# A change to a kernel

A Trainium2 kernel in Tile for eight cores. Each change is traced through the code before it is run; then its result is given, and at the end why.

## The inputs

From the reference program:

~~~python
D_MODEL = 1024
BATCH = 1
SEQ = 512
DEPTH = 1
D_MIX = D_MODEL
MOBA_HEADS = 8
MOBA_HEAD_DIM = 64
D_MOBA = MOBA_HEADS * MOBA_HEAD_DIM
GMLP_GROUPS = 8
GMLP_GROUP_DIM = 64
D_GMLP = GMLP_GROUPS * GMLP_GROUP_DIM
D_IN_PROJ = 3 * D_MOBA + 2 * D_GMLP
MOBA_BLOCK = 256
MOBA_TOPK = 3
Q_CHUNK = 128
GMLP_CHUNK = 128
NUM_BUCKETS = 32
REL_MAX_DISTANCE = 128
D_FF = -(-(8 * D_MODEL) // (3 * 256)) * 256
EPS = 1e-6
NEG = -1e9
kernel_name = 'hybrid_moba_chunked_gmlp_block'
_drawn_inputs = setup_float32
def setup_float32(seed: int = 0) -> dict:
    key = jax.random.key(0)
    ks = jax.random.split(key, 16)
    def nrm(k, shape, scale):
        return jax.random.normal(k, shape, jnp.float32) * scale
    return {
        'x': nrm(ks[0], (BATCH, SEQ, D_MODEL), 1.0),
        'rel_bias': nrm(ks[1], (NUM_BUCKETS, MOBA_HEADS), 0.3),
        'norm_mix': 1.0 + nrm(ks[2], (DEPTH, D_MODEL), 0.05),
        'w_in': nrm(ks[3], (DEPTH, D_MODEL, D_IN_PROJ), D_MODEL ** -0.5),
        'gmlp_ln_g': 1.0 + nrm(ks[4], (DEPTH, D_GMLP), 0.05),
        'gmlp_ln_b': nrm(ks[5], (DEPTH, D_GMLP), 0.02),
        'w_spatial': nrm(ks[6], (DEPTH, GMLP_GROUPS, GMLP_CHUNK, GMLP_CHUNK), GMLP_CHUNK ** -0.5),
        'b_spatial': 1.0 + nrm(ks[7], (DEPTH, GMLP_GROUPS, GMLP_CHUNK), 0.1),
        'out_norm_b': 1.0 + nrm(ks[8], (DEPTH, D_MOBA), 0.05),
        'out_norm_a': 1.0 + nrm(ks[9], (DEPTH, D_GMLP), 0.05),
        'w_out': nrm(ks[10], (DEPTH, D_MIX, D_MODEL), D_MIX ** -0.5),
        'norm_ffn': 1.0 + nrm(ks[11], (DEPTH, D_MODEL), 0.05),
        'w_gate': nrm(ks[12], (DEPTH, D_MODEL, D_FF), D_MODEL ** -0.5),
        'w_up': nrm(ks[13], (DEPTH, D_MODEL, D_FF), D_MODEL ** -0.5),
        'w_down': nrm(ks[14], (DEPTH, D_FF, D_MODEL), D_FF ** -0.5),
        'norm_final': 1.0 + nrm(ks[15], (D_MODEL,), 0.05),
    }
def setup_float32(seed=0):
    import zlib
    import numpy as np
    out = dict(_drawn_inputs(seed))
    spreads = {}
    factors = {'gmlp_ln_g': 3.917, 'gmlp_ln_b': 21.745}
    for name, (base, spread) in spreads.items():
        noise = np.random.default_rng([zlib.crc32(name.encode()), seed]).standard_normal(out[name].shape)
        drawn = base * np.exp(spread * noise) if base else spread * noise
        out[name] = __import__('jax').numpy.asarray(drawn.astype(out[name].dtype))
    for name, factor in factors.items():
        out[name] = (out[name] * factor).astype(out[name].dtype)
    return out
def setup_inputs():
    return {k: jnp.asarray(v).astype(jnp.bfloat16) for k, v in setup_float32(0).items()}
~~~

## The kernel

This version passes the check below.

~~~python
import math
from contextlib import ExitStack
import ml_dtypes
import numpy as np
import concourse.bass as bass
from concourse import mybir
from concourse.kernels.custom_comms.mesh import (
    tile_mesh_allgather_device,
    tile_mesh_alltoall_device,
)
ALU = mybir.AluOpType
ACT = mybir.ActivationFunctionType
AX = mybir.AxisListType
BF = mybir.dt.bfloat16
F32 = mybir.dt.float32
GROUPS = [list(range(8))]
ALL = ("core_a", "core_b", "hbm")
EPS = 1e-6
NEG = -1e9
def input_shard_spec():
    return {
        "rel_bias": (None, ALL),
        "gmlp_ln_g": (None, ALL),
        "gmlp_ln_b": (None, ALL),
        "w_spatial": (None, ALL, None, None),
        "b_spatial": (None, ALL, None),
        "w_gate": (None, None, ALL),
        "w_up": (None, None, ALL),
        "w_down": (None, ALL, None),
    }
def bucket_onehot():
    w = np.arange(640)
    dist = 511 - w
    n = np.maximum(dist, 0)
    nf = np.maximum(n, 16).astype(np.float32)
    large = 16 + (
        np.log(nf / np.float32(16)) / np.float32(math.log(128 / 16)) * np.float32(16)
    ).astype(np.int32)
    bucket = np.where(n < 16, n, np.minimum(large, 31))
    oh = np.zeros((33, 640), np.float32)
    oh[bucket, w] = 1.0
    oh[:, dist < 0] = 0.0
    oh[32, dist < 0] = NEG
    return oh.astype(ml_dtypes.bfloat16)
def const_bf16():
    c = np.zeros((128, 386), np.float32)
    p = np.arange(128)
    c[p, p] = 1.0
    c[p, 128 + 127 - p] = 1.0
    c[:, 256:384] = p[None, :] >= p[:, None]
    c[:64, 384] = 1.0 / 512
    c[64:, 385] = 1.0 / 512
    return c.astype(ml_dtypes.bfloat16)
def const_f32():
    p = np.arange(128)
    c = np.zeros((128, 160), np.float32)
    c[:, :128] = (p[:, None] % 32 == p[None, :] % 32) / 1024.0
    c[:, 128:] = (p[:, None] % 32 == np.arange(32)[None, :]) / 4.0
    return c
MT = [(0, 128), (128, 128), (256, 96)]
EXPSET = "exp_and_others"
def kernel(tc, ins, outs):
    nc = tc.nc
    out = outs[0]
    x = ins["x"][0]
    onehot_d = nc.inline_tensor(bucket_onehot(), name="bucket_onehot")
    cbf_d = nc.inline_tensor(const_bf16(), name="const_bf")
    cf_d = nc.inline_tensor(const_f32(), name="const_f")
    E = mybir.EngineType
    with ExitStack() as es:
        sb = es.enter_context(tc.sbuf_pool(name="sb", bufs=1))
        pp = es.enter_context(tc.psum_pool(name="pp", bufs=7))
        ps1 = es.enter_context(tc.psum_pool(name="ps1", bufs=1))
        es.enter_context(
            tc.manual_schedule(engines={E.PE, E.Activation, E.DVE, E.SP})
        )
        misc = ps1.tile([128, 512], F32, name="misc")
        def T(shape, dt, name):
            return sb.tile(shape, dt, name=name)
        def bank(name):
            return pp.tile([128, 512], F32, name=name, tag="bank")
        def small(name):
            return misc[:, 0:256]
        def mm(o, l, r, start=True, stop=True, **kw):
            nc.tensor.matmul(o, l, r, start=start, stop=stop, **kw)
        q2 = nc.scalar
        gq = nc.gpsimd
        xt = [T([128, 1024], BF, f"xt{i}") for i in range(4)]
        w_sb = T([128, 8, 320], BF, "w_sb")
        wv = ins["w_in"][0].rearrange("(k p) (c h j) -> p k c h j", p=128, c=5, h=8)
        def load_x(i):
            return (q2 if i < 2 else nc.sync).dma_start(out=xt[i][:], in_=x[128 * i : 128 * i + 128, :])
        load_x(0)
        cbf = T([128, 386], BF, "cbf")
        q2.dma_start(out=cbf[:, 0:128], in_=cbf_d[:, 0:128])
        load_x(1)
        nc.scalar.preload_act_table(ACT.Gelu_apprx_tanh)
        ident, anti, triu = cbf[:, 0:128], cbf[:, 128:256], cbf[:, 256:384]
        sel = cbf[:, 384:386]
        grows = T([8, 128], BF, "grows")
        gq.dma_start(out=grows[:], in_=ins["norm_mix"][0].rearrange("(k p) -> k p", p=128))
        tblc = T([33, 1], BF, "tblc")
        oh = T([33, 640], BF, "oh")
        gq.dma_start(out=tblc[0:32, :], in_=ins["rel_bias"][:, :])
        pid = nc.sync.partition_id()
        nc.sync.dma_start(out=oh[:], in_=onehot_d[:, :])
        def load_w(slot, c):
            nc.sync.dma_start(
                out=w_sb[:, :, 64 * slot : 64 * slot + 64],
                in_=wv[:, :, c, bass.ds(pid, 1), :].rearrange("p k o j -> p k (o j)"),
            )
        xr = [T([128, 256], BF, f"xr{h}") for h in range(2)]
        late = []
        def load_after(d, ins, reason):
            tc.add_manual_dep(
                d.ins, ins.name,
                mybir.DependencyInfo(mybir.DependencyClass.Sync, mybir.DependencyReason.DATA),
                reason=reason,
            )
        def load_late(o, i, ins_before=None):
            d = nc.sync.dma_start(out=o, in_=i)
            late.append(d.ins)
            depth = 4 if len(late) < 8 else 3
            if ins_before is not None:
                load_after(d, ins_before, "the exchange goes first")
            elif len(late) > depth:
                load_after(d, late[-1 - depth], "bound the loads in flight")
        rb = T([128, 5], BF, "rb")
        toep = T([128, 512], BF, "toep")
        dr = es.enter_context(tc.tile_pool(name="dr", bufs=1, space=bass.MemoryType.DRAM))
        rb_d = dr.tile([1, 640], BF, name="rb_d")
        def store_bias():
            nc.sync.dma_start(out=rb_d[:].rearrange("o (b p) -> p (o b)", p=128), in_=rb[:])
        def load_toep():
            src = rb_d[:]
            nc.sync.dma_start(out=toep[:], in_=bass.AP(src.tensor, src.offset, [[1, 128], [1, 512]]))
        growf = T([8, 128], BF, "growf")
        gfT = T([128, 8], F32, "gfT")
        gfin = T([128, 256], BF, "gfin")
        wo = T([128, 8, 1024], BF, "wo")
        wov = ins["w_out"][0].rearrange("(h r d) n -> h d r n", h=2, r=8)
        wg = T([128, 8, 352], BF, "wg")
        wu = T([128, 8, 352], BF, "wu")
        wd = T([128, 3, 1024], BF, "wd")
        def load_xr_piece(h, j):
            nc.sync.dma_start(
                out=xr[h][32 * j : 32 * j + 32, :],
                in_=x[bass.ds(pid * 32 + 256 * h, 32), 256 * j : 256 * j + 256],
            )
        def load_gain_piece(t, src, j):
            nc.sync.dma_start(
                out=t[32 * j : 32 * j + 32, :],
                in_=src[256 * j : 256 * j + 256].unsqueeze(0).broadcast_to([32, 256]),
            )
        def load_wo(n0, n1, ins_before=None):
            for n in range(n0, n1):
                r0, p = 2 * (n // 2), slice(64 * (n % 2), 64 * (n % 2) + 64)
                load_late(wo[p, r0 : r0 + 2, :], wov[n % 2, :, r0 : r0 + 2, :], ins_before)
                if n == 0:
                    load_small(1)
                elif 2 <= n < 4:
                    load_xr_piece(0, n - 2)
                elif n == 7:
                    load_xr_piece(0, 2)
                    load_xr_piece(0, 3)
        def load_ffn():
            load_small(len(small_loads))
            for k0 in range(0, 8, 4):
                for t, nm in ((wg, "w_gate"), (wu, "w_up")):
                    load_late(
                        t[:, k0 : k0 + 4, :],
                        ins[nm][0].rearrange("(k p) n -> p k n", p=128)[:, k0 : k0 + 4, :],
                    )
        identf = T([128, 128], F32, "identf")
        def load_last(ins_before):
            for m, (o, sz) in enumerate(MT):
                d = nc.sync.dma_start(out=wd[0:sz, m, :], in_=ins["w_down"][0, o : o + sz, :])
                if m == 0:
                    load_after(d, ins_before, "the exchange goes first")
                load_xr_piece(1, m)
            load_xr_piece(1, 3)
            for j in range(4):
                load_gain_piece(gfin, ins["norm_final"], j)
        wsp = T([128, 128], BF, "wsp")
        lnb = T([2, 64], BF, "lnb")
        rsb = T([2, 2, 128], BF, "rsb")
        nc.vector.memset(lnb[:], 1.0)
        lng = T([128, 64], BF, "lng")
        growo = T([8, 128], BF, "growo")
        cf = T([128, 160], F32, "cf")
        pair, selt = cf[:, 0:128], cf[:, 128:160]
        small_loads = [
            (cbf[:, 128:386], cbf_d[:, 128:386]),
            (wsp[:], ins["w_spatial"][0, 0]),
            (lng[:], ins["gmlp_ln_g"][0:1, :].broadcast_to([128, 64])),
            (cf[:], cf_d[:, :]),
        ]
        def load_rows():
            for o, i in (
                (growf[:], ins["norm_ffn"][0].rearrange("(k p) -> k p", p=128)),
                (growo[:, 0:64], ins["out_norm_b"][0].rearrange("(k p) -> k p", p=64)),
                (growo[:, 64:128], ins["out_norm_a"][0].rearrange("(k p) -> k p", p=64)),
            ):
                load_after(gq.dma_start(out=o, in_=i), pool_ins[-1], "the normalization goes first")
        def load_small(n):
            for _ in range(n):
                o, i = small_loads.pop(0)
                nc.sync.dma_start(out=o, in_=i)
        for o, i in (
            (lnb[0:1, :], ins["gmlp_ln_b"][0:1, :]),
            (rsb[1:2], ins["b_spatial"][0].unsqueeze(1).broadcast_to([1, 2, 128])),
        ):
            first = gq.dma_start(out=o, in_=i)
        for stream in ("s0", "s1", "y0", "y1", "h000", "h002", "h010", "h100", "h102", "h110", "z00", "z01", "z10", "z110", "z111", "o00", "o02", "o10", "o11", "o12", "o13"):
            tc.hold_ready_signals(GROUPS, first.ins, stream=stream)
        zero = T([128, 256], BF, "zero")
        nc.vector.memset(zero[:], 0.0)
        nhalf = T([128, 2], F32, "nhalf")
        nc.vector.memset(nhalf[:], -0.5)
        epst = T([128, 1], F32, "epst")
        nc.vector.memset(epst[:], EPS)
        onec = T([128, 1], BF, "onec")
        nc.vector.memset(onec[:], 1.0)
        ones = T([128, 128], BF, "ones")
        nc.vector.memset(ones[:], 1.0)
        nc.vector.memset(tblc[32:33, :], 1.0)
        v_sb = T([128, 4, 64], BF, "v_sb")
        def warm(n):
            ps = bank("warm")
            for _ in range(n):
                mm(ps[0:1, 0:256], zero[:, 0:1], zero[:])
        pool_ins = []
        def rsqrt_pool(name, src, n):
            t = T([128, n], F32, f"{name}_t")
            nc.vector.tensor_scalar(t[:], src, EPS, None, ALU.add)
            r = T([128, n], F32, f"{name}_r")
            pool_ins.append(nc.gpsimd.tensor_tensor(r[:], t[:], nhalf[:, 0:n], ALU.pow).ins)
            return r
        kT = T([64, 512], BF, "kT")
        gT = T([128, 8], F32, "gT")
        goT = T([128, 8], F32, "goT")
        st = [
            {"ms": T([128, 4], F32, f"ms{h}")} for h in range(2)
        ]
        def rel_bias_mm():
            bps = st[0]["bps"] = bank("bias")
            for b in range(5):
                mm(bps[:, b : b + 1], oh[:, 128 * b : 128 * b + 128], tblc[:])
        def mix_gain_mm():
            mm(misc[:, 8:16], grows[:], ident[0:8, 0:8])
        def bias_gain_out():
            nc.vector.tensor_copy(rb[:], misc[:, 0:5])
            nc.vector.tensor_copy(gT[:], misc[:, 8:16])
        def sq_act(i, part=None):
            w = 1024 if part is None else 512
            o = 0 if part is None else 512 * part
            junk = T([128, w], BF, f"junka{i}{part or 0}")
            st[i // 2]["sq_ins"] = nc.scalar.activation(
                junk[:], xt[i][:, o : o + w], ACT.Square, scale=1.0 / 32,
                accum_out=st[i // 2]["ms"][:, 2 * (part or 0) + i % 2 : 2 * (part or 0) + i % 2 + 1],
            ).ins
        def sq_dve(i, part):
            junk = T([128, 512], BF, f"junkb{i}{part}")
            o = 512 * part
            nc.vector.scalar_tensor_tensor(
                junk[:], xt[i][:, o : o + 512], 1.0 / 1024, xt[i][:, o : o + 512], ALU.mult, ALU.mult,
                accum_out=st[i // 2]["ms"][:, 2 * part + i % 2 : 2 * part + i % 2 + 1],
            )
        def x_rstd(h):
            s = st[h]
            s["rs"] = T([128, 2], F32, f"rs{h}")
            me = s["me"] = T([128, 2], F32, f"me{h}")
            if h == 0:
                nc.vector.tensor_scalar(me[:], s["ms"][:, 0:2], EPS, None, ALU.add)
            else:
                nc.vector.scalar_tensor_tensor(me[:], s["ms"][:, 0:2], EPS, s["ms"][:, 2:4], ALU.add, ALU.add)
            nc.gpsimd.tensor_tensor(s["rs"][:], me[:], nhalf[:], ALU.pow)
        def x_diag(h, cs=(0, 1)):
            s = st[h]
            if 0 in cs:
                s["dg"] = T([128, 2, 128], BF, f"dg{h}")
            for c in cs:
                nc.vector.tensor_scalar(
                    s["dg"][:, c, :], ident, s["rs"][:, c : c + 1], None, ALU.mult
                )
        def x_bcast(h):
            s = st[h]
            s["ps_rbc"] = bank(f"ps_rbc{h}")
            for c in range(2):
                mm(s["ps_rbc"][:, 128 * c : 128 * c + 128], ones[:], s["dg"][:, c, :])
        def x_bcast_out(h):
            s = st[h]
            s["rbc"] = T([128, 256], BF, f"rbc{h}")
            nc.scalar.copy(s["rbc"][:], s["ps_rbc"][:, 0:256])
        def transposes(h, c, khs=(0, 1)):
            if c == 0:
                st[h]["hT"] = T([128, 8, 256], BF, f"hT{h}")
            for kh in khs:
                ps = st[h][f"ps_t{c}{kh}"] = bank(f"ps_t{h}{c}{kh}")
                for k in range(4):
                    kk = 4 * kh + k
                    mm(ps[:, 128 * k : 128 * k + 128], xt[2 * h + c][:, 128 * kk : 128 * kk + 128], ident)
        def transposes_out(h, c, kh, on_act):
            hT = st[h]["hT"]
            psv = st[h][f"ps_t{c}{kh}"][:].rearrange("p (k t) -> p k t", k=4)
            if on_act:
                for k in range(4):
                    kk = 4 * kh + k
                    nc.scalar.activation(
                        hT[:, kk, 128 * c : 128 * c + 128], psv[:, k, :], ACT.Copy, scale=gT[:, kk : kk + 1]
                    )
            else:
                st[h]["hT_ins"] = nc.vector.tensor_tensor(
                    hT[:, 4 * kh : 4 * kh + 4, 128 * c : 128 * c + 128], psv,
                    gT[:, 4 * kh : 4 * kh + 4].unsqueeze(2).broadcast_to([128, 4, 128]), ALU.mult,
                ).ins
        def proj_tok(h, name, o, fill=None):
            hT = st[h]["hT"]
            ps = bank(f"ps_{name}{h}")
            for c in range(2):
                for k in range(8):
                    if k % 4 == 0 and fill:
                        fill(2 * c + k // 4)
                    mm(ps[:, 64 * c : 64 * c + 64], hT[:, k, 128 * c : 128 * c + 128], w_sb[:, k, o : o + 64],
                       k == 0, k == 7)
            st[h]["ps_" + name] = ps
        def proj_u(h, k0=0, k1=8):
            hT = st[h]["hT"]
            if k0 == 0:
                st[h]["ps_u"] = bank(f"ps_u{h}")
            for k in range(k0, k1):
                mm(st[h]["ps_u"][64:128, 0:256], w_sb[:, k, 128:192], hT[:, k, :], k == 0, k == 7,
                   tile_position=(0, 64))
        def proj_qk(h, k0=0, k1=8):
            hT = st[h]["hT"]
            if k0 == 0:
                st[h]["ps_qk"] = bank(f"ps_qk{h}")
            for k in range(k0, k1):
                mm(st[h]["ps_qk"][:, 0:256], w_sb[:, k, 0:128], hT[:, k, :], k == 0, k == 7)
        def ln_stats(h):
            s = st[h]
            gz2 = T([128, 2, 64], F32, f"gz2{h}")
            for c in range(2):
                if h == 0:
                    d = nc.vector.scalar_tensor_tensor(
                        gz2[:, c, :], s["gz"][:, c, :], 1.0 / 512, s["gz"][:, c, :], ALU.mult, ALU.mult,
                        accum_out=s["stt"][:, 2 + c : 3 + c],
                    )
                else:
                    d = nc.scalar.activation(
                        gz2[:, c, :], s["gz"][:, c, :], ACT.Square, scale=math.sqrt(1.0 / 512),
                        accum_out=s["stt"][:, 2 + c : 3 + c],
                    )
                if c == 0:
                    s["gz2_ins"] = d.ins
            sta = s["sta"] = T([128, 8, 4], F32, f"lnsta{h}")
            tile_mesh_allgather_device(
                tc, sta[:], s["stt"][:], "R p f -> S p R f", replica_groups=GROUPS, stream=f"s{h}"
            )
        def z_out(h):
            s = st[h]
            s["gz"] = T([128, 2, 64], F32, f"gz{h}")
            s["stt"] = T([128, 4], F32, f"lnst{h}")
            for c in range(2):
                nc.scalar.activation(
                    s["gz"][:, c, :], s["ps_z"][:, 64 * c : 64 * c + 64], ACT.Gelu_apprx_tanh,
                    scale=s["rs"][:, c : c + 1], accum_out=s["stt"][:, c : c + 1],
                )
        def u_scale(h):
            s = st[h]
            s["us"] = T([128, 256], F32, f"us{h}")
            nc.vector.tensor_tensor(
                s["us"][64:128, :], s["ps_u"][64:128, 0:256], s["rbc"][64:128, :], ALU.mult
            )
        def u_out(h):
            s = st[h]
            s["uT"] = T([128, 256], BF, f"uT{h}")
            nc.scalar.activation(s["uT"][64:128, :], s["us"][64:128, :], ACT.Gelu_apprx_tanh)
        GC = math.sqrt(2 / math.pi)
        GQ = math.sqrt(0.044715)
        class gelu_tanh_z:
            def __init__(self, h):
                self.s = st[h]
                self.x = self.s["ps_z"][:, 0:128]
                self.t = T([128, 128], F32, f"gezt{h}")
                self.k = T([128, 4], F32, f"gezk{h}")
                s = self.s
                s["gz"] = T([128, 2, 64], F32, f"gz{h}")
                s["stt"] = T([128, 4], F32, f"lnst{h}")
                s["eps"] = T([128, 2], F32, f"lneps{h}")
            def scales(self):
                s = self.s
                nc.vector.tensor_scalar(self.k[:, 0:2], s["rs"][:], GQ, None, ALU.mult)
                nc.vector.tensor_scalar(self.k[:, 2:4], s["rs"][:], GC, None, ALU.mult)
            def a(self):
                for c in range(2):
                    o = slice(64 * c, 64 * c + 64)
                    nc.scalar.activation(self.t[:, o], self.x[:, o], ACT.Square, scale=self.k[:, c : c + 1])
            def b(self):
                s = self.s
                nc.vector.scalar_tensor_tensor(self.t[:], self.t[:], 1.0, self.x, ALU.add, ALU.mult)
                nc.vector.tensor_scalar(s["eps"][:], s["me"][:], 4 * EPS, None, ALU.mult)
            def c(self):
                for c in range(2):
                    o = slice(64 * c, 64 * c + 64)
                    nc.scalar.activation(self.t[:, o], self.t[:, o], ACT.Tanh, scale=self.k[:, 2 + c : 3 + c])
            def d(self):
                s = self.s
                for c in range(2):
                    o = slice(64 * c, 64 * c + 64)
                    nc.vector.scalar_tensor_tensor(
                        s["gz"][:, c, :], self.t[:, o], 1.0, self.x[:, o], ALU.add, ALU.mult,
                        accum_out=s["stt"][:, c : c + 1],
                    )
        class gelu_tanh_u:
            def __init__(self, h):
                self.s = st[h]
                self.t = T([128, 256], F32, f"geut{h}")
            def a(self):
                self.x = self.s["us"][64:128, :]
                nc.scalar.activation(self.t[64:128, :], self.x, ACT.Square, scale=GQ)
            def b(self):
                t = self.t[64:128, :]
                nc.vector.scalar_tensor_tensor(t, t, 1.0, self.x, ALU.add, ALU.mult)
            def c(self):
                t = self.t[64:128, :]
                nc.scalar.activation(t, t, ACT.Tanh, scale=GC)
            def d(self):
                u = self.s["uT"] = T([128, 256], F32, "uT1")
                nc.vector.scalar_tensor_tensor(u[64:128, :], self.t[64:128, :], 1.0, self.x, ALU.add, ALU.mult)
        def q_out(h):
            s = st[h]
            qT = s["qT"] = T([64, 256], BF, f"qT{h}")
            nc.vector.scalar_tensor_tensor(
                qT[:], s["ps_qk"][0:64, 0:256], 0.125, s["rbc"][0:64, :], ALU.mult, ALU.mult
            )
        def k_out(h):
            s = st[h]
            nc.vector.tensor_tensor(
                kT[:, 256 * h : 256 * h + 256], s["ps_qk"][64:128, 0:256], s["rbc"][64:128, :], ALU.mult
            )
        def v_out(h):
            s = st[h]
            for c in range(2):
                nc.scalar.activation(
                    v_sb[:, 2 * h + c, :], s["ps_v"][:, 64 * c : 64 * c + 64], ACT.Copy, scale=s["rs"][:, c : c + 1]
                )
        def scores_bias(h, c):
            s = st[h]
            i = 2 * h + c
            n = 128 * (i + 1)
            ps = s[f"ps_s{c}"] = bank(f"ps_s{i}")[:, 0:n]
            mm(ps, anti, toep[:, 512 - n : 512], True, False)
        def scores_qk(h, c):
            s = st[h]
            n = 128 * (2 * h + c + 1)
            mm(s[f"ps_s{c}"], s["qT"][:, 128 * c : 128 * c + 128], kT[:, 0:n], False, True)
        def row_max(h, c):
            s = st[h]
            i = 2 * h + c
            nm = s[f"nm{c}"] = T([128, 1], F32, f"nm{i}")
            d = nc.vector.tensor_reduce(nm[:], s[f"ps_s{c}"], AX.X, ALU.max, negate=True)
            s["nm_ins"] = d.ins
        def softmax(h, c):
            s = st[h]
            i = 2 * h + c
            n = 128 * (i + 1)
            nm = s[f"nm{c}"]
            P = T([128, n], BF, f"P{i}")
            sm = T([128, 1], F32, f"sm{i}")
            nc.scalar.activation(P[:], s[f"ps_s{c}"], ACT.Exp, bias=nm[:], accum_out=sm[:])
            s[f"P{c}"], s[f"sm{c}"] = P, sm
        def p_recip(h, c):
            s = st[h]
            rs = s[f"rsm{c}"] = T([128, 1], F32, f"rsm{2 * h + c}")
            nc.vector.reciprocal(rs[:], s[f"sm{c}"][:])
        def p_diag(h, c):
            s = st[h]
            i = 2 * h + c
            rs = s[f"rsm{c}"]
            dg = T([128, 128], BF, f"dgp{i}")
            nc.vector.tensor_scalar(dg[:], ident, rs[:], None, ALU.mult)
            s[f"dgp{c}"] = dg
        def p_trans(h, c):
            s = st[h]
            i = 2 * h + c
            n = 128 * (i + 1)
            ps_p = bank(f"ps_p{i}")[:, 0:n]
            for b in range(i + 1):
                mm(ps_p[:, 128 * b : 128 * b + 128], s[f"P{c}"][:, 128 * b : 128 * b + 128], s[f"dgp{c}"][:])
            s[f"ps_p{c}"] = ps_p
        def p_out(h, c, copy):
            n = 128 * (2 * h + c + 1)
            st[h][f"PT{c}"] = T([128, n], BF, f"PT{2 * h + c}")
            copy(st[h][f"PT{c}"][:], st[h][f"ps_p{c}"])
        def pv(h, c):
            s = st[h]
            i = 2 * h + c
            if c == 0:
                s["ps_y"] = bank(f"ps_y{h}")
            for b in range(i + 1):
                mm(s["ps_y"][0:64, 128 * c : 128 * c + 128], v_sb[:, b, :],
                   s[f"PT{c}"][:, 128 * b : 128 * b + 128], b == 0, b == i)
        def y_out(h, copy):
            s = st[h]
            yv = s["ysend"][:].rearrange("p s t -> p (s t)")
            s["y_ins"] = copy(yv[0:64, :], s["ps_y"][0:64, 0:256]).ins
        def ln_sum(h):
            s = st[h]
            mv = s["mv"] = T([128, 4], F32, f"mv{h}")
            nc.vector.tensor_reduce(mv[:], s["sta"][:].rearrange("p r f -> p f r"), AX.X, ALU.add)
        def ln_mean(h):
            s = st[h]
            m2 = s["m2"] = T([128, 2], F32, f"m2{h}")
            nc.vector.scalar_tensor_tensor(
                m2[:], s["mv"][:, 0:2], 1.0 / (512 * 512), s["mv"][:, 0:2], ALU.mult, ALU.mult
            )
            mu = s["mu"] = T([128, 2], F32, f"mu{h}")
            nc.vector.tensor_scalar(mu[:], s["mv"][:, 0:2], 1.0 / 512, None, ALU.mult)
        def ln_var(h):
            s = st[h]
            var = s["var"] = T([128, 2], F32, f"var{h}")
            for c in range(2):
                nc.vector.scalar_tensor_tensor(
                    var[:, c : c + 1], s["mv"][:, 2 + c : 3 + c], s["m2"][:, c : c + 1], s["m2"][:, c : c + 1],
                    ALU.max, ALU.subtract,
                )
        def gmlp_rstd(h):
            s = st[h]
            if h == 0:
                s["rstd"] = rsqrt_pool("rstd0", s["var"][:], 2)
            else:
                nc.vector.tensor_tensor(s["var"][:], s["var"][:], s["eps"][:], ALU.add)
                s["rstd"] = T([128, 2], F32, "rstd1")
                nc.gpsimd.tensor_tensor(s["rstd"][:], s["var"][:], nhalf[:], ALU.pow)
        def gmlp_zb(h):
            s = st[h]
            mu = s["mu"]
            zb = T([128, 2, 64], BF, f"zb{h}")
            for c in range(2):
                nc.vector.scalar_tensor_tensor(
                    zb[:, c, :], s["gz"][:, c, :], mu[:, c : c + 1], lng[:], ALU.subtract, ALU.mult
                )
            s["zb"] = zb
        def gmlp_scale(h, cs=(0, 1)):
            s = st[h]
            if 0 in cs:
                s["wr"] = T([128, 2, 128], BF, f"wr{h}")
            for c in cs:
                nc.vector.tensor_scalar(s["wr"][:, c, :], wspT[:], s["rstd"][:, c : c + 1], None, ALU.mult)
        def mix_bias(h):
            mm(misc[64:128, 256:512], lnb[:], rsb[:].rearrange("p c t -> p (c t)"), True, False, tile_position=(0, 64))
        def gmlp_mix(h):
            s = st[h]
            s["ysend"] = T([128, 8, 32], BF, f"ysend{h}")
            for c in range(2):
                mm(misc[64:128, 256 + 128 * c : 384 + 128 * c], s["zb"][:, c, :], s["wr"][:, c, :],
                   False, c == 1, tile_position=(0, 64))
        def gmlp_out(h):
            s = st[h]
            yv = s["ysend"][:].rearrange("p s t -> p (s t)")
            if h == 0:
                nc.vector.tensor_tensor(yv[64:128, :], s["uT"][64:128, :], misc[64:128, 256:512], ALU.mult)
            else:
                nc.vector.scalar_tensor_tensor(
                    yv[64:128, :], s["uT"][64:128, :], 0.5, misc[64:128, 256:512], ALU.mult, ALU.mult
                )
        def send_y(h):
            s = st[h]
            Y = T([128, 8, 32], BF, f"Y{h}")
            tile_mesh_alltoall_device(tc, Y[:], s["ysend"][:], replica_groups=GROUPS, stream=f"y{h}")
            s["Y"] = Y
        def outproj_in(h):
            s = st[h]
            Y = s["Y"]
            Yg = T([128, 8, 32], BF, f"Yg{h}")
            nc.vector.tensor_tensor(
                Yg[:], Y[:], goT[:].unsqueeze(2).broadcast_to([128, 8, 32]), ALU.mult
            )
            sq = T([128, 8, 32], BF, f"sq{h}")
            nc.scalar.activation(sq[:], Y[:], ACT.Square)
            s.update(Yg=Yg, sq=sq)
        def outproj_norm(h):
            for r in range(8):
                for j in range(4):
                    mm(misc[32 * j : 32 * j + 32, 0:2], st[h]["sq"][:, r, :], sel, r == 0, r == 7,
                       tile_position=(0, 32 * j))
        def outproj_mm(h, r0=0, r1=8):
            s = st[h]
            if r0 == 0:
                s["psb"] = bank(f"psb{h}")
                s["psa"] = bank(f"psa{h}")
            for r in range(r0, r1):
                for j in range(4):
                    for hh, ps in ((0, s["psb"]), (1, s["psa"])):
                        mm(
                            ps[32 * j : 32 * j + 32, 0:256], s["Yg"][64 * hh : 64 * hh + 64, r, :],
                            wo[64 * hh : 64 * hh + 64, r, 256 * j : 256 * j + 256],
                            r == 0, r == 7, tile_position=(64 * hh, 32 * j),
                        )
        def x1_rab(h):
            s = st[h]
            s["rab"] = rsqrt_pool(f"rab{h}", misc[:, 0:2], 2)
        def x1_a(h, parts=(0, 1)):
            s = st[h]
            rab = s["rab"]
            if 0 in parts:
                s["x1t"] = T([128, 256], F32, f"x1t{h}")
                nc.vector.scalar_tensor_tensor(
                    s["x1t"][:], s["psb"][:, 0:256], rab[:, 0:1], xr[h][:], ALU.mult, ALU.add
                )
            if 1 in parts:
                x1b = s["x1b"] = T([128, 256], BF, f"x1b{h}")
                nc.vector.scalar_tensor_tensor(
                    x1b[:], s["psa"][:, 0:256], rab[:, 1:2], s["x1t"][:], ALU.mult, ALU.add
                )
                junk = T([128, 256], BF, f"junkx{h}")
                s["s1"] = T([128, 1], F32, f"s1{h}")
                nc.scalar.activation(junk[:], x1b[:], ACT.Square, accum_out=s["s1"][:])
        def x1_full(h):
            s = st[h]
            x1 = T([128, 256], F32, f"x1{h}")
            nc.vector.scalar_tensor_tensor(
                x1[:], s["psa"][:, 0:256], s["rab"][:, 1:2], s["x1t"][:], ALU.mult, ALU.add
            )
            s["x1"] = x1
        def x1_stat(h):
            s = st[h]
            mm(misc[:, 8:9], pair, s["s1"][:])
            s["r2"] = rsqrt_pool(f"r2{h}", misc[:, 8:9], 1)
        def x1_spread(h):
            s = st[h]
            s["ps_r2"] = bank(f"ps_r2{h}")
            mm(s["ps_r2"][:, 0:32], s["r2"][:].broadcast_to([128, 128]), selt)
        def x1_trans(h):
            s = st[h]
            s["ps_h"] = bank(f"ps_h{h}")
            for c in range(2):
                mm(s["ps_h"][:, 128 * c : 128 * c + 128], s["x1b"][:, 128 * c : 128 * c + 128], ident)
        def h2_gain(h, gs=(0, 1)):
            s = st[h]
            if 0 in gs:
                s["hg"] = [T([128, 4, 32], BF, f"hg{h}{g}") for g in range(2)]
            for g in gs:
                o = s["hg"][g]
                nc.vector.tensor_tensor(
                    o[:].rearrange("p (j c) t -> p c j t", c=2),
                    s["ps_h"][:, 0:256].rearrange("p (c j t) -> p c j t", c=2, j=4)[:, :, 2 * g : 2 * g + 2, :],
                    gfT[:].rearrange("p (j c) -> p c j", c=2)[:, :, 2 * g : 2 * g + 2]
                    .unsqueeze(3).broadcast_to([128, 2, 2, 32]),
                    ALU.mult,
                )
        def h2_out(h, gs=(0, 1)):
            s = st[h]
            if 0 in gs:
                s["H2"] = []
            for g in gs:
                h2 = T([128, 4, 32], BF, f"h2{h}{g}")
                nc.vector.tensor_tensor(
                    h2[:], s["hg"][g][:], s["ps_r2"][:, 0:32].unsqueeze(1).broadcast_to([128, 4, 32]), ALU.mult
                )
                n = 2 if g == 0 else 4
                for k in range(0, 4, n):
                    H2 = T([128, 8, 32 * n], BF, f"H2{h}{g}{k}")
                    tile_mesh_allgather_device(
                        tc, H2[:], h2[:, k : k + n, :].rearrange("p k t -> p (k t)"), "R p f -> S p R f",
                        replica_groups=GROUPS, stream=f"h{h}{g}{k}",
                    )
                    Hv = H2[:].rearrange("p r (k t) -> p k r t", k=n)
                    s["H2"] += [Hv[:, q] for q in range(n)]
        def gu_mm(h, m, gi, k0=0, k1=8):
            s = st[h]
            o, sz = MT[m]
            if gi == 0 and k0 == 0:
                s[f"ps_gu{m}"] = bank(f"ps_gu{h}{m}")
            ps = s[f"ps_gu{m}"]
            for k in range(k0, k1):
                x1n = s["H2"][k]
                if m < 2:
                    mm(ps[0:sz, 256 * gi : 256 * gi + 256], (wg, wu)[gi][:, k, o : o + sz], x1n, k == 0, k == 7)
                elif gi == 0:
                    for w, t in enumerate((wg, wu)):
                        mm(ps[64 * w : 64 * w + 64, 0:256], t[:, k, o : o + 64], x1n,
                           k == 0, k == 7, tile_position=(0, 64 * w))
                else:
                    for q in range(2):
                        for w, t in enumerate((wg, wu)):
                            p = 64 * q + 32 * w
                            mm(ps[p : p + 32, 256:384], t[:, k, o + 64 : o + 96], x1n[:, 4 * q : 4 * q + 4],
                               k == 0, k == 7, tile_position=(0, p))
        def gu_act(h, m):
            s = st[h]
            if m == 0:
                s["f"] = T([128, 3, 256], BF, f"f{h}")
            a = s[f"a{m}"] = T([128, 256], F32, f"a{h}{m}")
            ps = s[f"ps_gu{m}"]
            if m < 2:
                nc.scalar.activation(a[:], ps[:, 0:256], ACT.Silu)
                return
            nc.scalar.activation(a[0:64, :], ps[0:64, 0:256], ACT.Silu)
            for q in range(2):
                nc.scalar.activation(
                    a[64:96, 128 * q : 128 * q + 128], ps[64 * q : 64 * q + 32, 256:384], ACT.Silu
                )
        def gu_mul(h, m, parts=(0, 1)):
            s = st[h]
            a, f, ps = s[f"a{m}"], s["f"], s[f"ps_gu{m}"]
            if m < 2:
                nc.vector.tensor_tensor(f[:, m, :], a[:], ps[:, 256:512], ALU.mult)
                return
            if 0 in parts:
                nc.vector.tensor_tensor(f[0:64, m, :], a[0:64, :], ps[64:128, 0:256], ALU.mult)
            if 1 in parts:
                for q in range(2):
                    t = slice(128 * q, 128 * q + 128)
                    nc.vector.tensor_tensor(
                        f[64:96, m, t], a[64:96, t], ps[64 * q + 32 : 64 * q + 64, 256:384], ALU.mult
                    )
        def gu_out(h, m):
            gu_act(h, m)
            gu_mul(h, m)
        def gate_up(h, m):
            gu_mm(h, m, 0)
            gu_mm(h, m, 1)
            gu_out(h, m)
        def down_mm(h, c, n, ds, ms, per=2):
            s = st[h]
            if 0 in ds and 0 in ms:
                s[f"ps_d{c}{n}"] = bank(f"ps_d{h}{c}{n}")
            ps = s[f"ps_d{c}{n}"]
            for d in ds:
                dt = 2 * (n * per + d) + c
                for m in ms:
                    o, sz = MT[m]
                    mm(ps[:, 256 * d : 256 * d + 256], wd[0:sz, m, 128 * dt : 128 * dt + 128],
                       s["f"][0:sz, m, :], m == 0, m == 1)
        def down_out(h, c, n, per=2, split=False):
            s = st[h]
            if split:
                if n % 2 == 0:
                    s[f"zs{c}{n // 2}"] = T([128, 8, 2, 32], BF, f"zs{h}{c}{n // 2}")
                dst = s[f"zs{c}{n // 2}"][:, :, n % 2 : n % 2 + 1, :]
            else:
                if n == 0:
                    s[f"zs{c}"] = T([128, 8, 4, 32], BF, f"zs{h}{c}")
                dst = s[f"zs{c}"][:, :, n * per : n * per + per, :]
            s["zs_ins"] = (nc.scalar.copy if n % 2 == int(split) else nc.vector.tensor_copy)(
                dst.rearrange("p s d t -> p d s t"),
                s[f"ps_d{c}{n}"][:, 0 : 256 * per].rearrange("p (d s t) -> p d s t", d=per, s=8),
            ).ins
        def send_z(h, c, g=None):
            s = st[h]
            name = f"{h}{c}" + ("" if g is None else str(g))
            src = s["zs" + name[1:]]
            Z = s["Z" + name[1:]] = T([128, 8, 128 if g is None else 64], BF, f"Z{name}")
            tile_mesh_alltoall_device(
                tc, Z[:], src[:].rearrange("p s d t -> p s (d t)"), replica_groups=GROUPS, stream=f"z{name}"
            )
        ALL = (0, 2, 1)
        def down_begin(h, n0=0, n1=4):
            for n in range(n0, n1):
                down_mm(h, 0, n, (0,), (0, 2), 1)
        def down_first(h, between=None):
            for n in range(4):
                if n == 2 and between:
                    between()
                down_mm(h, 0, n, (0,), (1,), 1)
            for n in range(4):
                down_out(h, 0, n, 1)
        def down_last(h):
            for g in range(2):
                for n in (2 * g, 2 * g + 1):
                    down_mm(h, 1, n, (0,), ALL, 1)
                    down_out(h, 1, n, 1, split=True)
                send_z(h, 1, g)
        def down(h, c, per=2):
            for n in range(4 // per):
                if n == 0:
                    down_mm(h, c, n, (0,), (1,), per)
                down_mm(h, c, n, range(n == 0, per), ALL, per)
                down_out(h, c, n, per)
            send_z(h, c)
        def sum_z(h, c, g=None):
            s = st[h]
            if not g:
                s[f"ps_x{c}"] = bank(f"ps_x{h}{c}")
            ps = s[f"ps_x{c}"]
            if h == 1 and not g:
                mm(ps[:, 0:128], identf[:], s["x1"][:, 128 * c : 128 * c + 128], True, False)
            js = range(4) if g is None else (2 * g, 2 * g + 1)
            Z = s[f"Z{c}" + ("" if g is None else str(g))]
            if h == 0:
                for j in js:
                    mm(ps[32 * j : 32 * j + 32, 0:128], s[f"Zs{c}"][:, 32 * j : 32 * j + 32], identf[:],
                       tile_position=(0, 32 * j))
                return
            for r in range(8):
                for n, j in enumerate(js):
                    mm(ps[32 * j : 32 * j + 32, 0:128], Z[:, r, 32 * n : 32 * n + 32], ident,
                       False, r == 7, tile_position=(0, 32 * j))
        def add_z(c):
            s = st[0]
            zs = s[f"Zs{c}"] = T([128, 128], F32, f"Zs{c}")
            nc.vector.tensor_reduce(zs[:], s[f"Z{c}"][:].rearrange("p r f -> p f r"), AX.X, ALU.add)
        def final_x(h, c):
            s = st[h]
            if c == 0:
                if h == 0:
                    s["x2"] = T([128, 256], F32, f"x2{h}")
                s["s2"] = T([128, 2], F32, f"s2{h}")
                s["junk2"] = T([128, 256], BF, f"junkf{h}")
                s["xg"] = T([128, 256], F32, f"xg{h}")
            o = slice(128 * c, 128 * c + 128)
            x2 = s[f"ps_x{c}"][:, 0:128]
            if h == 0:
                nc.vector.tensor_tensor(s["x2"][:, o], x2, s["x1"][:, o], ALU.add)
                x2 = s["x2"][:, o]
            nc.scalar.activation(s["junk2"][:, o], x2, ACT.Square, accum_out=s["s2"][:, c : c + 1])
            nc.vector.tensor_tensor(s["xg"][:, o], x2, gfin[:, o], ALU.mult)
            if h == 0 and c == 1:
                s["ss"] = T([128, 1], F32, f"ss{h}")
                nc.vector.tensor_tensor(s["ss"][:], s["s2"][:, 0:1], s["s2"][:, 1:2], ALU.add)
        def final_stat(h):
            s = st[h]
            ps = bank(f"ps_f{h}")
            if h == 0:
                mm(ps[:, 0:1], pair, s["ss"][:])
                s["r3"] = rsqrt_pool(f"r3{h}", ps[:, 0:1], 1)
            else:
                for c in range(2):
                    mm(ps[:, 0:1], pair, s["s2"][:, c : c + 1], c == 0, c == 1)
                s["r3"] = T([128, 1], F32, f"r3{h}")
                nc.scalar.activation(s["r3"][:], ps[:, 0:1], ACT.Abs_reciprocal_sqrt, bias=epst[:])
        def final_out(h, j0=0, j1=4):
            s = st[h]
            if j0 == 0:
                s["o"] = T([128, 256], BF, f"o{h}")
                s["O"] = T([128, 8, 256], BF, f"O{h}")
                s["stores"] = []
            o, O = s["o"], s["O"]
            p = slice(32 * j0, 32 * j1)
            if h == 0:
                nc.vector.tensor_scalar(o[p], s["xg"][p], s["r3"][p], None, ALU.mult)
            else:
                nc.vector.tensor_scalar(o[0:64], s["xg"][0:64], s["r3"][0:64], None, ALU.mult)
                nc.scalar.activation(o[64:128], s["xg"][64:128], ACT.Copy, scale=s["r3"][64:128])
            ov = out[0, 256 * h : 256 * h + 256, :].rearrange("(r t) n -> t r n", r=8)
            step = 2 if h == 0 else 1
            for j in range(j0, j1, step):
                q = slice(32 * j, 32 * j + 32 * step)
                tile_mesh_allgather_device(
                    tc, O[q], o[q], "R p f -> S p R f", replica_groups=GROUPS, stream=f"o{h}{j}"
                )
            s["stores"] += [
                (ov[:, :, 256 * j : 256 * j + 256], O[32 * j : 32 * j + 32, :, :]) for j in range(j0, j1)
            ]
        def store_out(h, j0=0, j1=4, ins_before=None):
            for n, (o, i) in enumerate(st[h]["stores"][j0:j1]):
                d = nc.sync.dma_start(out=o, in_=i)
                if ins_before is not None and n == 0:
                    load_after(d, ins_before, "the last exchanges go first")
        dcopy, acopy = nc.vector.tensor_copy, nc.scalar.copy
        load_w(4, 4)
        load_w(2, 3)
        load_w(0, 0)
        warm(13)
        mix_gain_mm()
        transposes(0, 0)
        rel_bias_mm()
        sq_act(0)
        nc.scalar.copy(rb[:], st[0]["bps"][:, 0:5])
        load_w(1, 1)
        store_bias()
        load_x(2)
        load_w(3, 2)
        load_small(2)
        load_toep()
        nc.vector.tensor_copy(gT[:], misc[:, 8:16])
        transposes(0, 1)
        sq_act(1)
        transposes_out(0, 0, 0, False)
        transposes_out(0, 0, 1, False)
        transposes_out(0, 1, 0, False)
        x_rstd(0)
        transposes_out(0, 1, 1, False)
        warm(8)
        proj_tok(0, "z", 256)
        x_diag(0)
        z_out(0)
        x_bcast(0)
        x_bcast_out(0)
        ln_stats(0)
        load_after(load_x(3), st[0]["gz2_ins"], "the exchange goes first")
        load_wo(0, 7)
        proj_u(0)
        u_scale(0)
        u_out(0)
        nc.scalar.preload_act_table_set(EXPSET)
        ln_sum(0)
        ln_mean(0)
        ln_var(0)
        gmlp_rstd(0)
        load_rows()
        proj_qk(0)
        scores_bias(0, 0)
        scores_bias(0, 1)
        q_out(0)
        k_out(0)
        scores_qk(0, 0)
        scores_qk(0, 1)
        wspT = T([128, 128], BF, "wspT")
        mm(misc[:, 16:144], wsp[:], ident)
        proj_tok(0, "v", 192)
        sq_act(2, 0)
        row_max(0, 0)
        softmax(0, 0)
        row_max(0, 1)
        softmax(0, 1)
        nc.vector.tensor_tensor(wspT[:], misc[:, 16:144], triu, ALU.mult)
        mm(misc[0:1, 144:272], onec[:], wspT[:])
        v_out(0)
        p_recip(0, 0)
        p_diag(0, 0)
        gmlp_scale(0, (0,))
        p_recip(0, 1)
        p_diag(0, 1)
        gmlp_scale(0, (1,))
        gmlp_zb(0)
        p_trans(0, 0)
        transposes(1, 0)
        p_trans(0, 1)
        p_out(0, 0, acopy)
        nc.scalar.copy(rsb[0:1], misc[0:1, 144:272].unsqueeze(1).broadcast_to([1, 2, 128]))
        p_out(0, 1, acopy)
        transposes(1, 1, (0,))
        mix_bias(0)
        sq_act(2, 1)
        transposes_out(1, 0, 0, False)
        gmlp_mix(0)
        pv(0, 0)
        pv(0, 1)
        transposes(1, 1, (1,))
        gmlp_out(0)
        y_out(0, acopy)
        send_y(0)
        load_wo(7, 8, st[1]["hT_ins"])
        load_ffn()
        sq_act(3, 0)
        sq_act(3, 1)
        transposes_out(1, 0, 1, False)
        transposes_out(1, 1, 0, False)
        warm(3)
        def fill_z(i):
            if i == 1:
                gps = bank("gains")
                mm(gps[:, 0:8], growo[:], ident[0:8, 0:8])
                mm(gps[:, 8:16], growf[:], ident[0:8, 0:8])
                nc.vector.tensor_copy(goT[:], gps[:, 0:8])
                nc.vector.tensor_copy(gfT[:], gps[:, 8:16])
                outproj_in(0)
                transposes_out(1, 1, 1, False)
                warm(1)
            elif i == 2:
                warm(2)
            elif i == 3:
                outproj_norm(0)
                x1_rab(0)
                outproj_mm(0)
        proj_tok(1, "z", 256, fill_z)
        x_rstd(1)
        gz = gelu_tanh_z(1)
        x1_a(0, (0,))
        gz.scales()
        gz.a()
        x1_a(0, (1,))
        x_diag(1)
        proj_u(1)
        proj_qk(1, 0, 3)
        x1_trans(0)
        gz.b()
        gz.c()
        h2_gain(0, (0,))
        x1_stat(0)
        x_bcast(1)
        x_bcast_out(1)
        h2_gain(0, (1,))
        proj_qk(1, 3, 8)
        gz.d()
        ln_stats(1)
        q_out(1)
        scores_bias(1, 0)
        def spread(i):
            if i == 1:
                x1_spread(0)
                h2_out(0, (0,))
                k_out(1)
                h2_out(0, (1,))
                scores_bias(1, 1)
        proj_tok(1, "v", 192, spread)
        mix_bias(1)
        scores_qk(1, 0)
        scores_qk(1, 1)
        gu = gelu_tanh_u(1)
        u_scale(1)
        gu.a()
        row_max(1, 0)
        softmax(1, 0)
        row_max(1, 1)
        softmax(1, 1)
        load_last(st[1]["nm_ins"])
        v_out(1)
        ln_sum(1)
        p_recip(1, 0)
        ln_mean(1)
        p_diag(1, 0)
        ln_var(1)
        gmlp_rstd(1)
        p_recip(1, 1)
        p_diag(1, 1)
        gu.b()
        gmlp_zb(1)
        gmlp_scale(1)
        gu_mm(0, 0, 0, 0, 4)
        gu_mm(0, 2, 0, 0, 4)
        gu_mm(0, 0, 0, 4, 6)
        p_trans(1, 0)
        p_out(1, 0, acopy)
        gu.c()
        gu.d()
        gu_mm(0, 0, 0, 6, 8)
        gu_mm(0, 0, 1, 0, 3)
        p_trans(1, 1)
        p_out(1, 1, acopy)
        nc.scalar.preload_act_table(ACT.Silu)
        gu_mm(0, 0, 1, 3, 8)
        gmlp_mix(1)
        pv(1, 0)
        pv(1, 1)
        gmlp_out(1)
        y_out(1, dcopy)
        send_y(1)
        gu_out(0, 0)
        gu_mm(0, 2, 0, 4, 8)
        gu_mm(0, 2, 1)
        gu_mm(0, 1, 0, 0, 6)
        outproj_in(1)
        x1_full(0)
        outproj_norm(1)
        x1_rab(1)
        gu_out(0, 2)
        outproj_mm(1)
        gu_mm(0, 1, 0, 6, 8)
        gu_mm(0, 1, 1)
        x1_a(1)
        down_begin(0, 0, 1)
        x1_trans(1)
        down_begin(0, 1, 2)
        h2_gain(1)
        x1_stat(1)
        gu_out(0, 1)
        down_begin(0, 2, 4)
        down_mm(0, 1, 0, (0,), (0, 2))
        def h2_last():
            x1_spread(1)
            h2_out(1)
        down_first(0, h2_last)
        send_z(0, 0)
        x1_full(1)
        nc.vector.tensor_copy(identf[:], ident)
        down(0, 1)
        gu_mm(1, 0, 0, 0, 4)
        gu_mm(1, 2, 0, 0, 4)
        gu_mm(1, 0, 0, 4, 8)
        gu_mm(1, 0, 1)
        add_z(0)
        add_z(1)
        gu_out(1, 0)
        gu_mm(1, 2, 0, 4, 8)
        gu_mm(1, 2, 1)
        gu_act(1, 2)
        sum_z(0, 0)
        final_x(0, 0)
        sum_z(0, 1)
        final_x(0, 1)
        gu_mul(1, 2)
        gu_mm(1, 1, 0)
        gu_mm(1, 1, 1)
        final_stat(0)
        gu_out(1, 1)
        final_out(0, 0, 2)
        down_begin(1)
        down_first(1)
        send_z(1, 0)
        down_last(1)
        final_out(0, 2, 4)
        nc.scalar.preload_act_table(ACT.Abs_reciprocal_sqrt)
        sum_z(1, 0)
        final_x(1, 0)
        store_out(0, 0, 4, st[1]["zs_ins"])
        sum_z(1, 1, 0)
        sum_z(1, 1, 1)
        final_x(1, 1)
        final_stat(1)
        final_out(1)
        store_out(1)
~~~

## The check

Each version is built for the chip and then run in the instruction-level simulator with its race detector on. The run must end, and the outputs must be finite and agree with the reference within bounds. A version can fail by a data race, a semaphore race, a deadlock, NaN or inf, wrong values, a read of memory that it has not written, or a refusal by the build. The simulator fills memory that was never written with NaN and refuses most reads of bytes that still belong to an earlier tile. Tile gives a tile its slot at its first write; tiles of one tag take their slots in the order in which the code first writes them, while other ready work may be reordered; a deadlock over slots is found when the kernel is built.

## Change 1, to the kernel above

~~~diff
--- before.py
+++ after.py
@@ -791,7 +791,7 @@
             Z = s[f"Z{c}" + ("" if g is None else str(g))]
             if h == 0:
                 for j in js:
-                    mm(ps[32 * j : 32 * j + 32, 0:128], s[f"Zs{c}"][:, 32 * j : 32 * j + 32], identf[:],
+                    mm(ps[32 * j : 32 * j + 32, 0:128], s[f"Zs{c}"][:, 32 * j : 32 * j + 32], ident,
                        tile_position=(0, 32 * j))
                 return
             for r in range(8):
@@ -800,7 +800,7 @@
                        False, r == 7, tile_position=(0, 32 * j))
         def add_z(c):
             s = st[0]
-            zs = s[f"Zs{c}"] = T([128, 128], F32, f"Zs{c}")
+            zs = s[f"Zs{c}"] = T([128, 128], BF, f"Zs{c}")
             nc.vector.tensor_reduce(zs[:], s[f"Z{c}"][:].rearrange("p r f -> p f r"), AX.X, ALU.add)
         def final_x(h, c):
             s = st[h]
~~~

### Trace

1. The diff has two hunks.
 - Hunk one, in `sum_z`, branch `h == 0`: the moving operand of four matmuls per `c` changes from `identf[:]` (F32) to `ident` (BF). PSUM tile `ps_x0{c}` of tag "bank", the tile positions and the indices stay.
 - Hunk two, in `add_z`: `Zs{c}`, `[128, 128]`, changes from F32 to BF. It is the output of a `tensor_reduce` with `ALU.add`. Pool `sb`, names and shapes are unchanged.

2. Operand dtypes in hunk one. After the change the stationary operand is `Zs{c}[:, 32j:32j+32]`, BF, 128 rows by 32 columns; the moving one is `ident = cbf[:, 0:128]`, BF, 128 by 128. Both are bf16 and both start at partition 0. For j = 0 the output is `ps[0:32, 0:128]` at tile position (0, 0); for j = 1, `ps[32:64, ...]` at (0, 32); for j = 3, `ps[96:128, ...]` at (0, 96). The column tile equals the output's start partition each time, and 128 fp32 columns are 512 bytes of a 2 KiB bank. A mixed pair of F32 and BF would have been a doubt, but the two hunks change together, so no mixed pair arises.

3. Is `ident` written before it is read here? `q2.dma_start(out=cbf[:, 0:128], in_=cbf_d[:, 0:128])` runs near the start, and `transposes(0, 0)` already reads it. `c[p, p] = 1.0` is exact in bf16. The later load into `cbf[:, 128:386]` touches other columns. `identf` is still written by `nc.vector.tensor_copy(identf[:], ident)` and still read by `sum_z(1, c)` with the F32 `x1`, so that pair remains F32 on both sides.

4. Accumulation flags. Each of the four matmuls uses the defaults `start=True, stop=True` of `mm`. They write different 32-partition quadrants, and by the Trainium skill's PSUM page a first matmul clears bits over the bank in the quadrants it writes, so j = 1 leaves the bits and data of j = 0 alone. Nothing accumulates in this branch.

5. Space and order. Each `Zs{c}` falls from 512 to 256 bytes per partition in a pool with distinct names and `bufs=1`; there is no growth. The calls `add_z(0)`, `add_z(1)`, then `sum_z(0, 0)`, `sum_z(0, 1)` keep their places, so writer precedes reader and Tile draws the edges. No semaphore, stream or tag changes.

6. Values, if it ran. The eight bf16 pieces `Z[:, r, f]` for r = 0 to 7 are summed; the skill's vector page gives fp32 compute, so the rounding would fall on the output, a relative error of about 2^-9. `Z` itself already holds bf16 partial sums, and the final output is bf16. Values would therefore stay finite and close.

7. Is the reduction legal to the builder? The changed instruction is `nc.vector.tensor_reduce(zs[:], ..., AX.X, ALU.add)` with a bf16 destination. It is an additive reduction over r, eight terms, whose result is a 2-byte type. The check states that the build may refuse a kernel, and low-precision accumulation is one of the refusals it is known to make. The rest of the kernel fits such a rule: `ln_sum` reduces with `ALU.add` into `mv`, F32; `row_max` reduces into F32; every `accum_out` (`ms`, `stt`, `sm`, `s1`, `s2`) is F32. No printed line sums by `tensor_reduce` into bf16, and none around `add_z` declares that low precision is permitted. The bf16 destinations elsewhere are elementwise results, such as `scalar_tensor_tensor` into `junk`, whose sum goes to F32. The Trainium skill does not say how the builder applies this check, so the printed lines make it likely rather than certain.

8. Remaining reader. `final_x(0, c)` reads `ps_x{c}[:, 0:128]` as F32 PSUM through DVE with `x1` in SBUF: one PSUM operand, unchanged. That place closes.

9. Weighing. The matmul pair, banks, order, space and numbers all close. The one new kind of operand is the bf16 output of an additive `tensor_reduce`, with no permission written near it. A refusal there comes while the instruction is being built, ahead of any run. The forecast is a build refusal for low-precision accumulation; should the builder accept it, the small rounding would let the version pass.

Verdict before the run: the build refuses it (chance of passing: 18 in 100).

### Result

The version was refused by the build.

~~~text
ValueError: Not accumulating in float32! This might be a precision bug. Fix or silence `with nc.allow_low_precision(reason=...):`
~~~

## Trying a fix

Step 7 found this fault: "Not accumulating in float32!" answers the additive `tensor_reduce` in `add_z`, whose output `Zs{c}` hunk two made BF. The sum needs an F32 destination; a separate `tensor_copy` can then round it to the BF `Zs{c}` that the matmuls with `ident` read.

~~~diff
--- before.py
+++ after.py
@@ -802,5 +802,7 @@
             s = st[0]
             zs = s[f"Zs{c}"] = T([128, 128], BF, f"Zs{c}")
-            nc.vector.tensor_reduce(zs[:], s[f"Z{c}"][:].rearrange("p r f -> p f r"), AX.X, ALU.add)
+            zf = T([128, 128], F32, f"Zf{c}")
+            nc.vector.tensor_reduce(zf[:], s[f"Z{c}"][:].rearrange("p r f -> p f r"), AX.X, ALU.add)
+            nc.vector.tensor_copy(zs[:], zf[:])
         def final_x(h, c):
             s = st[h]
~~~

The reduction now ends in F32, as `ln_sum` does, and the rounding is an elementwise copy, so the refusal should go. Both matmul operands stay BF. The new tiles `Zf0` and `Zf1` add 512 bytes each per partition, small beside the pool's room. One bf16 rounding of the sum enters the values before a bf16 output. A tight bound on the values is the small remaining risk. Chance of passing: 93 in 100.

The patched version passed the check.

The run confirms that an F32 sum followed by a rounding copy builds and stays within the bounds; the patched version was not run on a chip. The patch cures the fault and keeps the bf16 operands of the change. It gives up space: `Zf{c}` and `Zs{c}` take 768 bytes per partition for each `c`, against 512 before the change, and it adds two copies. No other additive reduction needs mending.

## Why change 1 failed

The deciding rule comes from the message: an additive `tensor_reduce` whose output is not float32 is refused unless it stands inside `nc.allow_low_precision(reason=...)`. In the starting kernel the F32 dtype of `Zs{c}` protected the reduction in `add_z`. The Trainium skill's VectorE page gives FP32 internal compute, so the refusal turns on the declared output, where the sum would be rounded to bf16.

On a chip. The build refuses this version, so no program exists and nothing reaches a chip.

The trace in hindsight. The forecast was right. Step 7 decided it: it set the bf16 destination of an additive `tensor_reduce` beside the F32 outputs of `ln_sum` and of every `accum_out`, and noted that nothing around `add_z` permits low precision.

Step 7 rested partly on inference, since nothing printed before the run names the builder's check that the step calls known; the message settles that this bf16 sum is refused. The patched version passes with bf16 `Zs{c}` and `ident`, which bears out steps 2 to 4 on operands, identity and flags, and the single rounding of step 6. It does not test the smaller space of step 5, because it adds an F32 tile. The trace named no second fault, and none showed.

To carry over. When a change gives a tile a dtype narrower than float32, check whether any instruction writes it as the result of an additive `tensor_reduce`, and whether `nc.allow_low_precision` encloses that call.
